# A change to a kernel

A Trainium2 kernel in raw Bass. Each change is traced through the code before it is run; then its result is given, and at the end why.

## The inputs

From the reference program:

~~~python
D_MODEL = 1024
BATCH = 1
SEQ = 128
DEPTH = 1
DEC_BATCH = 1
DEC_SEQ = 512
PAST_LEN = 128
GRID_W = 64
CONV_WIDTH = D_MODEL // 2
DN_HEADS = 4
DN_DK = (D_MODEL // 2) // DN_HEADS
DN_DV = (D_MODEL // 2) // DN_HEADS
DN_KEY = DN_HEADS * DN_DK
DN_VAL = DN_HEADS * DN_DV
CHUNK = 64
D_FF = 2816
N_MOD = 9
EPS = 1e-6
PROJ_DIM = 3 * CONV_WIDTH + 2 * DN_KEY + 2 * DN_VAL + 4 * DN_HEADS
SPLITS = [CONV_WIDTH, 2 * CONV_WIDTH, 3 * CONV_WIDTH,
          3 * CONV_WIDTH + 2 * DN_KEY + DN_VAL,
          3 * CONV_WIDTH + 2 * DN_KEY + 2 * DN_VAL]
kernel_name = "hybrid_conv_gdn_macaron_diffusion_step"
_drawn_inputs = setup_inputs
def setup_inputs(seed: int = 0) -> dict:
    key = jax.random.key(seed)
    ks = jax.random.split(key, 24)
    nrm = lambda k, shape, s: jax.random.normal(k, shape, jnp.float32) * s
    gain = lambda k, shape: 1.0 + 0.02 * jax.random.normal(k, shape, jnp.float32)
    dt = jnp.exp(jax.random.uniform(ks[15], (DEPTH, 2, DN_HEADS), jnp.float32,
                                    np.log(1e-3), np.log(1e-1)))
    return {
        "x_prompt": nrm(ks[0], (BATCH, SEQ, D_MODEL), 1.0),
        "x_sample": nrm(ks[1], (DEC_BATCH, DEC_SEQ, D_MODEL), 1.0),
        "state_dn_fwd": nrm(ks[2], (DEC_BATCH, DEPTH, DN_HEADS, DN_DK, DN_DV), 1.0),
        "state_dn_bwd": nrm(ks[3], (DEC_BATCH, DEPTH, DN_HEADS, DN_DK, DN_DV), 1.0),
        "c": nrm(ks[4], (DEC_BATCH, D_MODEL), 1.0),
        "c_ctx": nrm(ks[5], (D_MODEL,), 1.0),
        "w_ada": nrm(ks[6], (DEPTH, D_MODEL, N_MOD * D_MODEL), 0.5 * D_MODEL ** -0.5),
        "b_ada": nrm(ks[7], (DEPTH, N_MOD * D_MODEL), 0.02),
        "norm_ffn1": gain(ks[8], (DEPTH, D_MODEL)),
        "w_ffn1_in": nrm(ks[9], (DEPTH, D_MODEL, 2 * D_FF), D_MODEL ** -0.5),
        "w_ffn1_out": nrm(ks[10], (DEPTH, D_FF, D_MODEL), D_FF ** -0.5),
        "norm_mix": gain(ks[11], (DEPTH, D_MODEL)),
        "w_mix_in": nrm(ks[12], (DEPTH, D_MODEL, PROJ_DIM), D_MODEL ** -0.5),
        "conv_w": nrm(ks[13], (DEPTH, 3, CONV_WIDTH), 3 ** -0.5),
        "dn_conv_w": nrm(ks[14], (DEPTH, 3, 2 * DN_KEY + DN_VAL), 3 ** -0.5),
        "dn_a_log": jnp.log(jax.random.uniform(ks[16], (DEPTH, 2, DN_HEADS), jnp.float32, 1.0, 16.0)),
        "dn_dt_bias": dt + jnp.log(-jnp.expm1(-dt)),
        "dn_norm": gain(ks[17], (DEPTH, DN_DV)),
        "w_mix_out": nrm(ks[18], (DEPTH, CONV_WIDTH + DN_VAL, D_MODEL), (CONV_WIDTH + DN_VAL) ** -0.5),
        "norm_ffn2": gain(ks[19], (DEPTH, D_MODEL)),
        "w_ffn2_in": nrm(ks[20], (DEPTH, D_MODEL, 2 * D_FF), D_MODEL ** -0.5),
        "w_ffn2_out": nrm(ks[21], (DEPTH, D_FF, D_MODEL), D_FF ** -0.5),
        "norm_final": gain(ks[22], (D_MODEL,)),
    }
def setup_inputs(seed=0):
    import zlib
    import numpy as np
    out = dict(_drawn_inputs(seed))
    spreads = {}
    factors = {'state_dn_bwd': 2.887,
     'norm_ffn1': 8.0,
     'dn_norm': 64.0,
     'norm_ffn2': 21.738,
     'norm_final': 7.935}
    for name, (base, spread) in spreads.items():
        noise = np.random.default_rng([zlib.crc32(name.encode()), seed]).standard_normal(out[name].shape)
        drawn = base * np.exp(spread * noise) if base else spread * noise
        out[name] = __import__('jax').numpy.asarray(drawn.astype(out[name].dtype))
    for name, factor in factors.items():
        out[name] = (out[name] * factor).astype(out[name].dtype)
    return out
~~~

## The kernel

This version passes the check below. Parts that the changes do not touch are left out, as marked.

~~~python
from contextlib import ExitStack
import numpy as np
import concourse.bass as bass
from concourse import mybir
F32 = mybir.dt.float32
F32R = mybir.dt.float32r
BF16 = mybir.dt.bfloat16
ALU = mybir.AluOpType
ACT = mybir.ActivationFunctionType
P = 128
D = 1024
KD = D // P
TP, TS = 128, 512
T = TP + TS
TH = T // 2
NC = T // P
FF = 2816
CUT = 3
# ... lines 19 to 25 stand in the diff
CW = D // 2
QKV0 = 3 * CW
Z0 = QKV0 + 3 * CW
AB0 = Z0 + CW
NAB = 4 * HEADS
# ... lines 31 to 41 left out
U_F1I = 0
U_F1O = U_F1I + 2 * NP[0]
U_MI = U_F1O + 3 * KD
# ... lines 45 to 48 left out
U_IN, U_OUT = (U_F1I, U_F2I), (U_F1O, U_F2O)
A_F1I = 0
A_F1O = A_F1I + 2 * NP[0]
# ... lines 52 to 84 left out
def hybrid_layer(nc, x_prompt, x_sample, state_f, state_b, c, c_ctx, w_ada, b_ada, norm1, w1i, w1o, norm_mix,
# ... lines 86 to 88 left out
    with ctx:
        sem = lambda name: ctx.enter_context(nc.semaphore(name))
        place = {"at": 16512}
        def sb(name, shape, dt, at=None):
            size = int(np.prod(shape[1:])) * (2 if dt == BF16 else 4)
            if at is None:
                at = place["at"]
                place["at"] += (size + 31) // 32 * 32
            return nc.alloc_sbuf_tensor_at(name, shape, dt, offset=at)
        x = sb("x", [P, KD, T], F32)
        at_h = place["at"]
# ... lines 100 to 111 left out
        rinv = sb("rinv", [P, T + 2], F32)
        at_ssq = place["at"]
        ssq = sb("ssq", [P, T], F32)
        mod = sb("mod", [P, 9 * KD, 2], F32)
        gain = sb("gain", [P, 3, KD, 2], F32)
        gate = sb("gate", [P, 3, KD, 2], F32)
        vec = sb("vec", [P, NROWS], F32)
        bada = sb("bada", [P, 9 * KD], F32)
        ident = sb("ident", [P, P], F32)
        ones = sb("ones", [P, 1], F32)
# ... lines 122 to 129 stand in the diff
        xin = sb("xin", [P, NC, D], F32, at=at_g)
        xsq = sb("xsq", [P, NC, D], F32, at=at_g + 24 * KB)
        vrow = sb("vrow", [NROWS, P], F32, at=at_g + 20 * KB)
        brow = sb("brow", [9 * KD, P], F32, at=at_g + 20 * KB + 512)
        at_ada = at_g + (KF + 8) * 4 * T
        ADA = 4
        ada_w = sb("ada_w", [P, ADA, 2048], F32, at=at_ada)
# ... lines 137 to 142 stand in the diff
        yc = sb("yc", [P, 4, T], F32, at=at_g + 16 * B)
        ot = sb("ot", [P, HEADS, T], F32, at=at_g + 20 * B)
        wab = sb("wab", [P, KD, NAB], F32, at=at_g + 20 * B)
        wab_2 = sb("wab_2", [P, KD, 2, NAB], F32R, at=at_g + 20 * B + 512)
        abt = sb("abt", [2 * NAB, T + 2], F32, at=at_g + 20 * B + 1536)
# ... lines 148 to 170 left out
        for name, width in (("ab", NC * NAB), ("adt", 16)):
# ... lines 172 to 221 left out
        GB = KF * B
        g32 = sb("g32", [P, KF, T], F32, at=at_g)
        g2_lo = sb("g2_lo", [P, KF, T], F32R, at=at_g)
        g2_hi = sb("g2_hi", [P, KF, T], F32R, at=at_g + GB)
# ... lines 226 to 245 left out
        p1, u2, u3 = ssq[:, 0:TH], rinv[:, 0:TH], rinv[:, TH:T]
# ... lines 247 to 254 left out
        adap, adat = ps[6], ps[7]
        in_id, in_vec = sem("in_id"), sem("in_vec")
        in_x = [sem(n) for n in ("in_x0_wab", "in_x1_tri", "in_x2_lev", "in_x3_sf", "in_x4_sb")]
        in_wab, in_tri, in_lev = in_x[0:3]
        WAB_IN, TRI_IN, LEV_IN, S_IN = 16 + 16, 16 + 80, 16 + 48, 16 + 16
        pk_in, solved = sem("pk_in"), sem("solved")
        in_s = in_x[3:5]
        w_in = [sem(f"w_in{s}") for s in range(2)]
        hi_ready, lo_ready, mm_done = sem("hi_ready"), sem("lo_ready"), sem("mm_done")
# ... lines 264 to 269 stand in the diff
        hh_rdy, h_rdy, pb_rdy = sem("hh_rdy"), sem("h_rdy"), sem("pb_rdy")
        sa_rdy, gp_rdy, gh_rdy, g_rdy = sem("sa_rdy"), sem("gp_rdy"), sem("gh_rdy"), sem("g_rdy")
        x_upd = sem("x_upd")
        vsum, vhi, vlo = sem("vsum"), sem("vhi"), sem("vlo")
        r_in = [sem("r_in_even"), sem("r_in_odd")]
        sum_rdy, oh_rdy, op_rdy, pr_done = sem("sum_rdy"), sem("oh_rdy"), sem("op_rdy"), sem("pr_done")
        act_ev, dve_ev = sem("act_ev"), sem("dve_ev")
        dve_step = sem("dve_step")
        gain_rdy = sem("gain_rdy")
        def seq(engine):
            count = [0]
            def link(instruction):
                count[0] += 1
                instruction.then_inc(dve_step, 1)
                engine.wait_ge(dve_step, count[0])
            return link
        cv_rdy, qs_rdy, q2_rdy, ssm, ss_rdy, st_rdy, qn_rdy = (sem(n) for n in (
            "cv_rdy", "qs_rdy", "q2_rdy", "ssm", "ss_rdy", "st_rdy", "qn_rdy"))
        k_mm, u_read, kk_rdy = sem("k_mm"), sem("u_read"), sem("kk_rdy")
        cc_rdy, u_rdy, uc_rdy, y_rdy, z_rdy = (sem(n) for n in ("cc_rdy", "u_rdy", "uc_rdy", "y_rdy", "z_rdy"))
        wab_h, wab_rdy, ab_mm, ab_ev = (sem(n) for n in (
            "wab_h", "wab_rdy", "ab_mm", "ab_ev"))
        tok_tr, tok_evA, tok_evB = sem("tok_tr"), sem("tok_evA"), sem("tok_evB")
        act_g, dve_g, gsum = sem("act_g"), sem("dve_g"), sem("gsum")
        pair = lambda n: [sem(f"{n}{d}") for d in range(2)]
        row_rdy, erow_rdy, rowm, dt_rdy, lt_rdy, qk_rdy = (pair(n) for n in (
            "row_rdy", "erow_rdy", "rowm", "dt_rdy", "lt_rdy", "qk_rdy"))
        x_mm, xm_rdy, tr_mm, tt_mm, t_rdy, lev_rdy = (sem(n) for n in (
# ... lines 298 to 300 left out
        re_rdy, rc_rdy, eq_rdy, e_rdy, wa_rdy, wc_rdy, ls_rdy = (sem(n) for n in (
            "re_rdy", "rc_rdy", "eq_rdy", "e_rdy", "wa_rdy", "wc_rdy", "ls_rdy"))
        in_sel, st_sel, SEL_ST = pair("in_sel"), sem("st_sel"), 16 * 8
        st_lt, in_lt = sem("st_lt"), sem("in_lt")
# ... lines 305 to 307 left out
        osq_rdy, oq_rdy, osum, ort_rdy, orr_rdy, oz_rdy, ob_mm, on_rdy, yh_rdy, yl_rdy = (sem(n) for n in (
            "osq_rdy", "oq_rdy", "osum", "ort_rdy", "orr_rdy", "oz_rdy", "ob_mm", "on_rdy", "yh_rdy", "yl_rdy"))
        xg_rdy, y_tr, y_ev, y_fin, out_done = (sem(n) for n in (
# ... lines 311 to 319 left out
        SA0 = (0, NP[0])
# ... lines 321 to 340 left out
        def solved_part(b, part, d):
            m, size = 16 * chunks_of(b), P * HEADS * BS * chunks_of(b)
            src = x_of[b] if (part == 0) == (d == 1) else sub["xt"]
# ... lines 344 to 352 left out
        def _(sp):
            for t in range(NC):
                src = x_prompt[0] if t == 0 else x_sample[0, (t - 1) * P:t * P, :]
                sp.dma_start(xin[:, t, :], src).then_inc(in_x[t], 16)
            def load_w(u, slot, src, kt, wait=True):
                if wait:
                    sp.wait_ge(lo_ready, u - 1)
                sp.dma_start(w_raw[:, slot, 0:kt * P].rearrange("p (k f) -> p k f", k=kt),
                             src).then_inc(w_in[slot], 16)
            ada_v = w_ada[0].rearrange("(k p) f -> p k f", p=P)
            def load_ada(n, s, k, col, width):
                if not (isinstance(n, int) and n < ADA):
                    sp.wait_ge(ada_mm, n - ADA + 1)
                sp.dma_start(ada_w[:, s, 0:width], ada_v[:, k, bass.ds(col, width)]).then_inc(ada_in[s], 16)
            def load_half(n, j, col):
                if n >= ADA:
                    sp.wait_ge(ada_mm, n - ADA + 1)
                sp.dma_start(ada_w[:, n % ADA, :].rearrange("p (k f) -> p k f", k=2),
                             ada_v[:, 2 * j:2 * j + 2, col:col + D]).then_inc(ada_in[n % ADA], 16)
            def load_quarter(n, j, col):
                sp.dma_start(ada_w[:, n, :].rearrange("p (k f) -> p k f", k=4),
                             ada_v[:, 4 * j:4 * j + 4, col:col + 512]).then_inc(ada_in[n], 16)
            w_in_v = [w[0].rearrange("(k p) f -> p k f", p=P) for w in (w1i, w2i)]
            w_out_v = [w[0].rearrange("(k p) f -> p k f", p=P) for w in (w1o, w2o)]
            for j in range(2):
                load_quarter(j, j, D)
            for u in range(2):
                load_w(u, u, w_in_v[0][:, :, u * FF:u * FF + P], KD, wait=False)
            for j in range(2):
                load_quarter(2 + j, j, D + 512)
            for j in range(4):
                load_half(4 + j, j, 0)
            def load_in(i):
# ... lines 386 to 399 stand in the diff
                        k0, k1 = KO[q % 3]
                        load_w(u0 + 6 * jj + q, q % 2, src[:, k0:k1, bass.ds(2 * P * jj + P * (q // 3), P)], k1 - k0)
            def load_pair(f, s, q, cols):
                for b in range(2):
                    dst = raw_of(f, s, q)[:, b, :].rearrange("p (k f) -> p k f", k=KD)
                    sp.dma_start(dst, w_in_v[f][:, :, cols(b)]).then_inc(r_in[q], 16)
            pair_cols = lambda i: lambda b: slice(P * i + b * FF, P * i + b * FF + P)
            def load_pairs(f):
                sp.wait_ge(mm_done, U_OUT[f])
                load_pair(f, S0[f] + 1, 1, pair_cols(NP[f] + 1))
                with sp.Fori(S0[f] // 2 + 1, SE[f] // 2) as r:
                    for q in range(2):
# ... lines 412 to 421 stand in the diff
                i, d = divmod(g, 2)
                n = step(PREPARED[i], d)
                if d == 1 and i % 2 == 0:
                    for e in range(0 if i else 1, 2):
# ... lines 426 to 444 left out
            def unpack(b):
                sp.wait_ge(solved, b + 1)
                for part in (0, 2) if b == 0 else range(4):
                    for d in range(2):
                        dst, src = solved_part(b, part, d)
                        sp.dma_start(dst, src).then_inc(st_sel, 16)
# ... lines 451 to 548 left out
            for t in range(NC):
                sp.wait_ge(*((y_fin, 1), (y_ev, KD + 1), (y_fin, 2), (y_ev, KD + 3), (y_fin, 3))[t])
                dst = y_prompt[0] if t == 0 else y_sample[0, (t - 1) * P:t * P, :]
                sp.dma_start(dst, yo[:, t, :]).then_inc(out_done, 16)
            sp.wait_ge(out_done, 16 * NC + 32)
        @block.tensor
        def _(pe):
            def unit(u, slot, kt, hi, lo, a_slot, start=True, stop=True, k0=0, h_wait=None, wide=True,
# ... lines 557 to 601 left out
            pe.transpose(ps[0][:, P:P + 9 * KD], brow[:, :], ident[0:9 * KD, 0:9 * KD]).then_inc(vec_tr, 1)
            for t in range(2, NC):
                turn_x(t)
            def ada_step(n, k):
                pe.wait_ge(ada_in[n % ADA], 16 * (n // ADA + 1))
                for g in range(4):
                    last = pe.matmul(adap[32 * g:32 * g + 32, 0:512], ccol[:, k, :],
                                     ada_w[:, n % ADA, g * 512:(g + 1) * 512], start=k == 0, stop=k == KD - 1)
                last.then_inc(ada_mm, 1)
            def half_step(n, j):
                pe.wait_ge(ada_in[n % ADA], 16 * (n // ADA + 1))
                for k in range(2 * j, 2 * j + 2):
                    for g in range(4):
                        at = D * (k % 2) + g * 256
                        last = pe.matmul(adap[32 * g:32 * g + 32, 0:256], ccol[:, k, :], ada_w[:, n % ADA, at:at + 256],
                                         start=k == 0, stop=k == KD - 1)
                last.then_inc(ada_mm, 1)
            def quarter_step(n, j):
                pe.wait_ge(ada_in[n], 16)
                for k in range(4 * j, 4 * j + 4):
                    for g in range(4):
                        at = 512 * (k % 4) + g * P
# ... lines 624 to 636 stand in the diff
            ada_turn(0, 1)
            pe.wait_ge(x_ev, 2 * NC)
            spread(0)
            quarter_step(2, 0)
            def first_pair():
# ... lines 642 to 649 left out
                between = {0: lambda: quarter_step(3, 1), 1: lambda: ada_turn(1, 1), 5: lambda: half_step(4, 0),
                           6: lambda: half_step(5, 1), 7: lambda: half_step(6, 2)}
# ... lines 652 to 659 left out
                ada_turn(2, 2)
                pe.wait_ge(gain_rdy, 3)
# ... lines 662 to 672 left out
            def swiglu_in(i, u0, a0, after=(lambda: None, lambda: None)):
                for b in range(2):
                    acc_wait(a0 // 2 + i, b)
                    unit(u0 + 2 * i + b, b, KD, h_hi, h_lo, b)
                    after[b]()
            def ada_steps(s, half):
# ... lines 679 to 694 stand in the diff
                for k in range(4):
                    wh, wl = (t[:, k * P:k * P + P] for t in w[0:2])
                    for n, (a, m) in enumerate(((wh, v[0]), (wh, v[1]), (wl, v[0]))):
                        last = pe.matmul(to, a, m[:, k, :], start=not again and k == 0 and n == 0, stop=k == 3 and n == 2,
                                         skip_group_check=again)
                last.then_inc(pr_done, 1)
            def seven(f, s, q):
                X, Y, Z, W = xyzw[q]
                T1, T2, T3, T4 = (V[f][n] for n in ("T1", "T2", "T3", "T4"))
                first = isinstance(s, int) and s == S0[f]
                early = isinstance(s, int) and s < S0[f] + 2
                if early:
                    acc_wait(A_OUT[f] // 2 - 2 + (1 if first else 2), 0)
                    pe.wait_ge(*tl_rdy(f, 4 if first else 6))
                else:
                    pe.wait_ge(*c11_rdy(s - 2))
                product(s, 0, X, A11, b11_g if first else B11)
# ... lines 712 to 714 left out
                if early:
                    acc_wait(A_OUT[f] // 2 - 2 + (1 if first else 2), 1)
# ... lines 717 to 732 left out
            def strassen(f):
# ... lines 734 to 736 left out
                with pe.Fori(S0[f] // 2 + 1, SE[f] // 2) as r:
                    for q in range(2):
                        seven(f, 2 * r + q, q)
            def banks_free(f):
                def wait(j):
                    if j == 0:
                        pe.wait_ge(*c11_rdy(SE[f] - 1))
                        pe.wait_ge(*u2_rdy(SE[f] - 1))
                    elif j == 1:
                        pe.wait_ge(*c21_rdy(SE[f] - 1))
                        pe.wait_ge(*c12_rdy(SE[f] - 1))
                return wait
            strassen(0)
            def swiglu_out(u0, a0, g0, g_hi, g_lo, before=lambda j: None, after=lambda j: None, upto=KD):
                for j in range(upto):
                    s = j % 2
                    before(j)
                    acc_wait(a0 // 2 + j // 2, s)
                    for b, (k0, k1) in enumerate(KO):
# ... lines 756 to 762 stand in the diff
                    pe.wait_ge(qn_rdy, NC)
                    pe.wait_ge(dve_g, 2)
                else:
                    pe.wait_ge(dt_rdy[d], n)
                for h in range(HEADS):
                    last = pe.matmul(hs(ps[4 + d], h), gsm["gc"][:, d, PREPARED[n], h:h + 1].to_broadcast([P, P]),
                                     ident[:, :], start=h == 0, stop=True, is_transpose=True, skip_group_check=True)
                last.then_inc(row_rdy[d], 1)
            def mask_row(n, d):
                if n > 0:
                    pe.wait_ge(erow_rdy[d], n)
                pe.matmul(ps[4 + d][:, :], identb[:, :], negb[:, d:d + 1, :].to_broadcast([P, HEADS, P]),
# ... lines 775 to 972 left out
            for n in range(-1, NC):
                nx, more = n + 1, n < NC - 1
# ... lines 975 to 1076 left out
            def turned(j):
                pe.wait_ge(xg_rdy, j + 1)
                if j > 0:
                    pe.wait_ge(y_ev, j)
                turn_y(j)
# ... lines 1082 to 1111 left out
        def _(act):
# ... lines 1113 to 1118 left out
            act.dma_start(ident[:, :], consts[:, C_ID:C_ID + P]).then_inc(in_id, 16)
# ... lines 1120 to 1134 left out
            nc.scalar.activation(vec[:, :], ps[0][:, 0:NROWS], ACT.Copy).then_inc(vec_rdy, 1)
            nc.scalar.activation(bada[:, :], ps[0][:, P:P + 9 * KD], ACT.Copy).then_inc(vec_rdy, 1)
            act.wait_ge(misc_set, 5)
            act.wait_ge(sq_rdy, NC)
            nc.scalar.activation(rms[:, :], rms[:, :], ACT.Sqrt, bias=eps[:, :], scale=1.0 / D).then_inc(rt_rdy, 1)
            act.wait_ge(vec_rdy, 2)
            nc.scalar.activation(ccol[:, :, 0:2], vec[:, 0:16].rearrange("p (i k) -> p k i", i=2), ACT.Silu
                                 ).then_inc(vec_rdy, 1)
            def square(n, k, wait, to=None, t0=0, t1=T):
                act.wait_ge(*wait)
                if n > KD + 1:
# ... lines 1146 to 1156 stand in the diff
                                     ).then_inc(rt_rdy, 1)
            def spread_out(m):
                act.wait_ge(sum_mm, 2 * m + 1)
# ... lines 1160 to 1166 stand in the diff
                last.then_inc(hh_rdy, 1)
            ada_out(0, P)
            for u in range(2):
                split_hi(u, u, KD, 0, first=True)
            for k in range(4):
                gained_hi(0, k)
            ada_out(1, P)
# ... lines 1174 to 1176 left out
            ada_out(2, 256)
# ... lines 1178 to 1182 left out
            def swiglu_in(i, u0, a0, i0, between=lambda: None):
                if not (isinstance(i, int) and i == 0):
                    split_hi(u0 + 2 * i + 1, 1, KD, u0 // 2 + i)
                split_hi(u0 + 2 * i + 2, 0, KD, u0 // 2 + i + 1)
                between()
                gate_in(i, a0, i0)
            def split_out(u0, q):
                k0, k1 = KO[q % 3] if q < 3 * KD or u0 == U_F2O else (0, KD)
                split_hi(u0 + q, q % 2, k1 - k0, (u0 + q) // 2)
            def normed(f, k):
                act.wait_ge(*n_rdy(f, k))
                for i, t0, t1 in GROUPS:
                    last = nc.scalar.activation(hf[:, k, t0:t1], xn[k % 2][:, t0:t1], ACT.Identity,
                                                scale=gain[:, 2 * f, k, i:i + 1], bias=mod[:, 6 * KD * f + k, i:i + 1])
                last.then_inc(vhi, 1)
            def part_hi(f, i, v, src):
                if i < 4:
                    act.wait_ge(*tsum(f, i))
                nc.scalar.activation(v[0][:, :, :], src, ACT.Copy).then_inc(vhi, 1)
# ... lines 1202 to 1214 left out
            def operand_hi(s, p, w, src):
                nc.scalar.activation(w[0][:, :], src, ACT.Copy).then_inc(oh_rdy, 1)
# ... lines 1217 to 1232 left out
            def seven(f, s, q, prep=True, before_c11=lambda: None):
                X, Y, Z, W = xyzw[q]
                first = isinstance(s, int) and s == S0[f]
# ... lines 1236 to 1241 left out
                nc.scalar.activation(p1, X, ACT.Copy).then_inc(act_ev, 1)
                hi_last(f, s, q, ((mm_done, U_OUT[f]),) * 2 if first else ((pr_done, 7 * s - 1), (pr_done, 7 * s)))
                if first:
                    part_hi(f, 5, B21, hf[:, 4:KD, 0:TH])
                    part_hi(f, 6, B22, hf[:, 4:KD, TH:T])
                    for i in range(2):
                        act.wait_ge(*tl_rdy(f, 4))
                        nc.scalar.activation(B11[i][:, :, :], b11_g[i][:, :, :].bitcast(F32), ACT.Copy).then_inc(vhi, 1)
# ... lines 1250 to 1257 left out
            def halve_hi(f, k):
                last = 7 * (SE[f] - 1)
                act.wait_ge(pr_done, last + (6 if k >= 12 else ((2, 4, 3), (2, 3, 4))[f][k // 4]))
                if k >= 20:
                    act.wait_ge(op_rdy, 7 * SE[f])
                act.wait_ge(*g_made(f, k))
                nc.scalar.activation(g2_hi[:, k, :], g32[:, k, :], ACT.Copy).then_inc(gh_rdy, 1)
            def strassen(f):
# ... lines 1266 to 1273 left out
                def out_early():
                    act.wait_ge(pr_done, 7 * SE[f] - 6)
                    split_out(U_OUT[f], 0)
                    for k in range(0, 6):
                        halve_hi(f, k)
                seven(f, SE[f] - 1, 1, prep=False, before_c11=out_early)
                halve_hi(f, 6)
                halve_hi(f, 7)
                act.wait_ge(pr_done, 7 * SE[f] - 1)
                split_out(U_OUT[f], 1)
                halve_hi(f, 8)
                act.wait_ge(*c12_rdy(SE[f] - 1))
                nc.scalar.activation(c12, c12, ACT.Silu).then_inc(act_ev, 1)
                for k in range(9, 17):
                    halve_hi(f, k)
                split_out(U_OUT[f], 2)
# ... lines 1290 to 1308 stand in the diff
                        split_out(u0, 3 * j + 2)
                    if j < KD - 1 or more:
                        split_out(u0, 3 * j + 3)
            def after_ffn1(j):
# ... lines 1313 to 1319 stand in the diff
            split_hi(U_MI + 2, 0, KD, U_MI // 2 + 1)
            spread_out(1)
            split_hi(U_MI + 3, 1, KD, U_MI // 2 + 1)
            flat = lambda t: t[:, :, :].rearrange("p h j -> p (h j)")
# ... lines 1324 to 1327 left out
            def tok(t):
# ... lines 1329 to 1333 left out
                nc.scalar.activation(ktok[:, t, :], ps[4 if t < 2 else 1][:, :], ACT.Copy).then_inc(tok_evA, 1)
            def x_out(n, m):
# ... lines 1336 to 1338 left out
                nc.scalar.activation(flat(Xm), ps[6 if n == 0 and m < 2 else 3][:, :], ACT.Copy).then_inc(xm_rdy, 1)
            def t_out(n, m):
                act.wait_ge(tt_mm, 2 * n + m + 1)
                nc.scalar.activation(flat(Tm), ps[0][:, :], ACT.Copy).then_inc(t_rdy, 1)
            def rows_on(n):
# ... lines 1344 to 1347 left out
                for i, dst in ((2, re_of(n, 1)), (3, rc_of(n, 1))):
                    nc.scalar.activation(flat(dst), flat(Re[0]), ACT.Identity, scale=rows[:, i:i + 1]).then_inc(eq_rdy, 1)
# ... lines 1350 to 1353 left out
            for n in range(28):
                evicted = (acc_free[n % 2], A_MI // 2 + n // 2 + 1)
                if n == 4:
                    act.wait_ge(in_wab, WAB_IN)
                    nc.scalar.activation(wab_2[:, :, 0, :], wab[:, :, :], ACT.Copy).then_inc(wab_h, 1)
# ... lines 1359 to 1371 left out
                if n == 25:
                    act.wait_ge(solved, 1)
                    for part in (1, 3):
                        for d in range(2):
                            dst, src = solved_part(0, part, d)
                            act.dma_start(dst, src).then_inc(st_sel, 16)
# ... lines 1378 to 1590 left out
        def _(dve):
            link = seq(dve)
            def split_lo(u, slot, kt):
                dve.wait_ge(hi_ready, u + 1)
                nc.vector.tensor_tensor(w_lo[:, slot, 0:kt * P], w_raw[:, slot, 0:kt * P],
                                        w_hi[:, slot, 0:kt * P].bitcast(F32), ALU.subtract).then_inc(lo_ready, 1)
# ... lines 1597 to 1601 left out
            for n in range(2 * NC):
                dve.wait_ge(x_tr, n + 1)
                t, k0 = n // 2, 4 * (n % 2)
                nc.vector.tensor_copy(x[:, k0:k0 + 4, t * P:t * P + P], ps[2 + n % 4][:, :].rearrange(
                    "p (k f) -> p k f", k=4)).then_inc(x_ev, 1)
            def ada_cols(n, base, blocks):
                dve.wait_ge(ada_tr, n + 1)
                if n == 0:
                    dve.wait_ge(vec_rdy, 2)
                for b in range(blocks):
                    src = adat[:, b * P:b * P + P].rearrange("p (g i) -> p g i", i=32)
                    for i in range(2):
                        lo = base + b
                        last = nc.vector.tensor_tensor(
                            mod[:, bass.ds(lo, 4, blocks), i], src[:, :, i], bada[:, bass.ds(lo, 4, blocks)], ALU.add)
                last.then_inc(mod_rdy, 1)
            def gains(m, k0=0, k1=KD):
                row = (R_N1, R_NM, R_N2)[m]
                for i in range(2):
                    last = nc.vector.scalar_tensor_tensor(
                        out=gain[:, m, k0:k1, i], in0=mod[:, (3 * m + 1) * KD + k0:(3 * m + 1) * KD + k1, i], scalar=1.0,
                        in1=vec[:, row + k0:row + k1], op0=ALU.add, op1=ALU.mult)
                return last
            def add_squares(m, k, t0=0, t1=T):
                dve.wait_ge(sq_rdy, NC + KD * (m - 1) + k + 1)
                src = (sa, pn)[k % 2][:, t0:t1]
# ... lines 1628 to 1635 left out
            def shift_columns(m):
                sh = mod[:, 3 * m * KD:(3 * m + 1) * KD, :]
                link(nc.vector.tensor_copy(h_hi[:, :, T:T + 2], sh))
                return nc.vector.tensor_tensor(h_lo[:, :, T:T + 2], sh, h_hi[:, :, T:T + 2].bitcast(F32), ALU.subtract)
# ... lines 1640 to 1675 left out
            def split_out(u0, q):
                k0, k1 = KO[q % 3] if q < 3 * KD or u0 == U_F2O else (0, KD)
                split_lo(u0 + q, q % 2, k1 - k0)
            def normed(f, k):
                if k > 1:
                    dve.wait_ge(*hf_rdy(f, k - 2))
                nc.vector.tensor_tensor(xn[k % 2][:, :], x[:, k, :], rinv[:, 0:T], ALU.mult).then_inc(vsum, 1)
            def gate_first(f, i):
                dve.wait_ge(acc_free[1], A_IN[f] // 2 + i + 1)
                dve.wait_ge(sa_rdy, i + (SA0[f] + 1))
                dst = g32[:, i, :] if isinstance(i, int) else g32[:, bass.ds(i, 1), :].rearrange("p a t -> p (a t)")
# ... lines 1687 to 1712 left out
            def last_sum(f, s, q):
                ra = raw_of(f, s, q)[:, 0, :]
                dve.wait_ge(sum_rdy, 4 * s + 3)
                if not (isinstance(s, int) and s == S0[f]):
                    dve.wait_ge(op_rdy, 7 * s)
                nc.vector.tensor_tensor(S4f[:, :], ra[:, HW4:], S2[2][:, :], ALU.subtract).then_inc(sum_rdy, 1)
            def operand_lo(s, p, w, src):
                dve.wait_ge(oh_rdy, 7 * s + (p + 1))
                nc.vector.tensor_tensor(w[1][:, :], src, w[0][:, :].bitcast(F32), ALU.subtract).then_inc(op_rdy, 1)
            def gate_pair(f, s):
# ... lines 1723 to 1726 left out
                dst = g32[:, i, :] if isinstance(i, int) else g32[:, bass.ds(i, 1), :].rearrange("p a t -> p (a t)")
                nc.vector.tensor_tensor(dst, sa[:, 0:T], pn[:, 0:T], ALU.mult).then_inc(gp_rdy, 1)
            def seven(f, s, q, prep=True, before_c21=lambda: None):
                X, Y, Z, W = xyzw[q]
                raw = raw_of(f, s, q)
                first = isinstance(s, int) and s == S0[f]
                if not first:
                    dve.wait_ge(pr_done, 7 * s)
                    nc.vector.tensor_tensor(c12, u2, xyzw[1 - q][3], ALU.add).then_inc(dve_ev, 1)
# ... lines 1736 to 1745 left out
                nc.vector.tensor_tensor(u2, p1, Y, ALU.add).then_inc(dve_ev, 1)
# ... lines 1747 to 1751 left out
                nc.vector.tensor_tensor(u3, u2, Z, ALU.add).then_inc(dve_ev, 1)
# ... lines 1753 to 1758 left out
                nc.vector.tensor_tensor(c22, u3, W, ALU.add).then_inc(dve_ev, 1)
# ... lines 1760 to 1767 left out
                nc.vector.tensor_tensor(c21, u2, Z, ALU.add).then_inc(dve_ev, 1)
# ... lines 1769 to 1775 left out
            def strassen(f):
# ... lines 1777 to 1804 left out
                def out_early():
                    halve_lo(f, 0)
                    halve_lo(f, 1)
                    dve.wait_ge(pr_done, 7 * SE[f] - 2)
# ... lines 1809 to 1812 left out
                dve.wait_ge(pr_done, 7 * SE[f])
                nc.vector.tensor_tensor(c12, u2, xyzw[1][3], ALU.add).then_inc(dve_ev, 1)
                for k in range(4, 7):
                    halve_lo(f, k)
                gate_pair(f, SE[f] - 1)
                halve_lo(f, 7)
                split_out(U_OUT[f], 1)
                for k in range(8, 15):
                    halve_lo(f, k)
                split_out(U_OUT[f], 2)
                for k in range(15, KF):
                    halve_lo(f, k)
            def swiglu_in(i, between=lambda: None, mid=lambda: None):
                if i > 0:
                    split_lo(U_F1I + 2 * i + 1, 1, KD)
                unit_scaled(0, 2 * i, 0)
                mid()
                split_lo(U_F1I + 2 * i + 2, 0, KD)
# ... lines 1831 to 1859 stand in the diff
                        in1=x[:, j, t0:t0 + b1 - b0], op0=ALU.mult, op1=ALU.add)
# ... lines 1861 to 1881 stand in the diff
            split_lo(U_MI + 2, 0, KD)
            def taps(n):
                dve.wait_ge(cv_rdy, n + 1)
                tile = qkv_tile(n)
                before, after = (vec[:, R_DNC + 12 * w + tile:R_DNC + 12 * w + tile + 1] for w in (0, 2))
                for d, tap in ((1, before), (0, after)):
                    for g, t0, t1 in GROUPS:
                        ins = nc.vector.scalar_tensor_tensor(
                            out=cv[:, t0 + d:t1 - 1 + d], in0=cc[:, t0 + 1 - d:t1 - d], scalar=tap,
                            in1=cv[:, t0 + d:t1 - 1 + d], op0=ALU.mult, op1=ALU.add)
                    link(ins)
                dve.sem_inc(uc_rdy, 1)
            G = gsm
            def gates_first():
# ... lines 1896 to 1898 left out
                link(nc.vector.tensor_copy(G["ab"][:, :], ps[6][:, 0:NC * NAB]))
# ... lines 1900 to 1906 left out
                for d in range(2):
                    nc.vector.tensor_scalar(G["t3"][:, d], ab4[:, 2 * d + 1], -1.0, None, ALU.mult).then_inc(ab_ev, 1)
# ... lines 1909 to 1932 left out
            def prepare(i, d):
# ... lines 1934 to 1946 left out
                nc.vector.tensor_tensor(flat(QKp[d]), ps[7][:, :], flat(DT[d]), ALU.mult).then_inc(qk_rdy[d], 1)
                if d == 1 and i % 2 == 0:
                    for e in range(2):
                        dve.wait_ge(lt_rdy[e], i + 1)
                    if i == 0:
                        nc.vector.tensor_tensor(flat(LTp[1]), flat(LTp[1]), flat(LTp[0]), ALU.add).then_inc(ls_rdy, 1)
                    else:
                        for e in range(2):
                            nc.vector.tensor_tensor(flat(LTp[e]), flat(LTp[e]), flat(LTp[3 - e]), ALU.add).then_inc(ls_rdy, 1)
            def sub_start(b):
# ... lines 1957 to 1963 left out
                nc.vector.tensor_tensor(neg[half:P, :, :], u[half:P, :, :].rearrange("p a b -> p b a"),
                                        mask[half:P, :, :], ALU.mult).then_inc(u_read, 1)
# ... lines 1966 to 1987 left out
            def update(n, m):
                dve.wait_ge(tr_mm, 3 * n + m + 1)
                for i, (dst, rdy) in enumerate(((re_of(n, m), re_rdy), (rc_of(n, m), rc_rdy))):
# ... lines 1991 to 1994 left out
                    nc.vector.scalar_tensor_tensor(out=flat(dst), in0=ps[7][:, :], scalar=rows[:, 2 * m + i:2 * m + i + 1],
                                                   in1=flat(dst), op0=ALU.mult, op1=ALU.add).then_inc(rdy, 1)
            def rows_add(n):
                dve.wait_ge(rc_rdy, 2 * n + 1)
                for i, dst in enumerate((re_of(n, 1), rc_of(n, 1))):
                    dve.wait_ge(eq_rdy, 2 * n + i + 1)
                    nc.vector.scalar_tensor_tensor(out=flat(dst), in0=flat(Rc[0]), scalar=rows[:, 3 - i:4 - i],
                                                   in1=flat(dst), op0=ALU.mult, op1=ALU.add).then_inc(e_rdy, 1)
# ... lines 2003 to 2145 left out
            def o_out(n, d):
                c0 = chunk(n, d)
                dve.wait_ge(o_mm[d], n + 1)
                dst = ot[:, :, c0 * P:c0 * P + P]
# ... lines 2150 to 2152 left out
            for n in range(-1, NC):
                nx, more = n + 1, n < NC - 1
# ... lines 2155 to 2301 left out
        def _(pool):
# ... lines 2303 to 2318 left out
            def expand(dst, n, i):
                src = sel[:, n % 2, i, :].rearrange("p (h a c) -> p h a c", h=HEADS, a=1)
# ... lines 2321 to 2398 left out
~~~

## The check

Each version is built for the chip and then run in the instruction-level simulator with its race detector on. The run must end, and the outputs must be finite and agree with the reference within bounds. A version can fail by a data race, a semaphore race, a deadlock, NaN or inf, wrong values, a read of memory that it has not written, or a refusal by the build. The simulator fills memory that was never written with NaN and refuses most reads of bytes that still belong to an earlier tile.

## Change 1, to the kernel above

~~~diff
--- before.py
+++ after.py
@@ -19,7 +19,7 @@
 TCUT = CUT * P
 KF = FF // P
 KO = ((0, 8), (8, 15), (15, 22))
-NP = (10, 4)
+NP = (8, 4)
 S0 = (0, KF - NP[0])
 SE = (S0[1], S0[1] + KF - NP[1])
 HEADS = 4
@@ -122,8 +122,10 @@
         eps = sb("eps", [P, 1], F32)
         eps_o = sb("eps_o", [P, 1], F32)
         rms = sb("rms", [P, NC], F32)
+        ones_t = ones[:, 0:1].to_broadcast([P, P])
+        silu_c = sb("silu_c", [P, KD, 2], F32)
+        pick = sb("pick", [P, 33], F32)
         assert place["at"] <= 229344, place["at"]
-        ones_t = ones[:, 0:1].to_broadcast([P, P])
         KB = 1024
         def raw_of(f, s, q):
             return w_first[f] if isinstance(s, int) and s == S0[f] else (w_raw, w_more)[q]
@@ -137,6 +139,9 @@
         ada_r = sb("ada_r", [P, 512], F32, at=at_ada + ADA * 8 * KB)
         ccol = sb("ccol", [P, KD, 32], F32, at=at_ada + ADA * 8 * KB + 2048)
         assert at_ada + ADA * 8 * KB + 2048 + 1024 <= at_g + 2 * KF * 4 * T
+        cw_acc = sb("cw_acc", [P, 2, D], F32, at=at_h + 4 * 4 * (T + 2))
+        cw_raw = sb("cw_raw", [P, 2, D], F32, at=at_h + 4 * (KD + 4) * (T + 2))
+        cw_r = rinv
         B = 4 * T
         qkv = sb("qkv", [P, 12, T], F32, at=at_g)
         zs = sb("zs", [P, 4, T], F32, at=at_g + 12 * B)
@@ -264,6 +269,7 @@
         acc_free = [sem(f"acc_free{s}") for s in range(2)]
         ada_in = [sem(f"ada_in{s}") for s in range(ADA)]
         ada_mm, ada_row, ada_tr, mod_rdy = sem("ada_mm"), sem("ada_row"), sem("ada_tr"), sem("mod_rdy")
+        cw_in, ac_rdy = [sem("cw_in0"), sem("cw_in1")], sem("ac_rdy")
         misc_set, vec_tr, vec_rdy = sem("misc_set"), sem("vec_tr"), sem("vec_rdy")
         x_tr, x_ev = sem("x_tr"), sem("x_ev")
         sq_rdy, ssq_rdy, sum_mm, rt_rdy, r_rdy = (sem(n) for n in ("sq_rdy", "ssq_rdy", "sum_mm", "rt_rdy", "r_rdy"))
@@ -386,14 +392,32 @@
                 for b in range(2):
                     load_w(2 * i + b, b, w_in_v[0][:, :, P * i + b * FF:P * i + b * FF + P], KD)
             load_in(1)
-            for s in range(3):
+            for s in range(2):
                 for half in range(2):
                     for k in range(4):
                         load_ada(8 * s + (8 + 4 * half + k), k, 4 * half + k, 2 * D * s + 2 * D, 2 * D)
                     load_in(2 * s + half + 2)
             for j in range(4):
-                load_half(32 + j, j, 8 * D)
-            load_in(8)
+                load_half(24 + j, j, 6 * D)
+            load_in(NP[0] - 2)
+            def load_columns(n):
+                if n > 1:
+                    sp.wait_ge(ac_rdy, 2 * n - 2)
+                sp.dma_start(cw_raw[:, n % 2, :], ada_v[:, n % KD, (7 + n // KD) * D:(8 + n // KD) * D]
+                             ).then_inc(cw_in[n % 2], 16)
+            def load_out_columns(u0, src):
+                for q in range(3 * KD):
+                    k0, k1 = KO[q % 3]
+                    load_w(u0 + q, q % 2, src[:, k0:k1, P * (q // 3):P * (q // 3) + P], k1 - k0)
+                    if q == 2:
+                        sp.wait_ge(op_rdy, 7 * SE[0])
+                        load_columns(0)
+                        load_columns(1)
+                    j, b = divmod(q, 3)
+                    first = 4 * (j - 2)
+                    for n in {0: (first + 2,), 1: (first + 3, first + 4), 2: (first + 5,)}[b]:
+                        if 2 <= n < 2 * KD:
+                            load_columns(n)
             def load_out(u0, src):
                 with sp.Fori(0, KD // 2) as jj:
                     for q in range(6):
@@ -412,10 +436,10 @@
                         sp.wait_ge(op_rdy, 14 * r + (7 * q - 8))
                         load_pair(f, None, q, lambda b: bass.ds(2 * P * r + (P * (NP[f] - S0[f] + q) + b * FF), P))
                 sp.wait_ge(op_rdy, 7 * (SE[f] - 2) + 6)
-                load_out(U_OUT[f], w_out_v[f])
+                (load_out if f else load_out_columns)(U_OUT[f], w_out_v[f])
             sp.wait_ge(*hf_rdy(0, KD - 1))
             load_pair(0, S0[0], 0, pair_cols(NP[0]))
-            load_in(9)
+            load_in(NP[0] - 1)
             load_pairs(0)
             w_mi_v = w_mi[0].rearrange("(k p) f -> p k f", p=P)
             def prep_store(g):
@@ -624,13 +648,20 @@
                         last = pe.matmul(adap[32 * g:32 * g + 32, 0:P], ccol[:, k, :], ada_w[:, n, at:at + P],
                                          start=k == 0, stop=k == KD - 1)
                 last.then_inc(ada_mm, 1)
-            def ada_turn(n, blocks):
+            def ada_turn(n, blocks, src=ada_r):
                 pe.wait_ge(ada_row, n + 1)
                 if n > 0:
                     pe.wait_ge(mod_rdy, n)
                 for b in range(blocks):
-                    last = pe.transpose(adat[:, b * P:b * P + P], ada_r[:, b * P:b * P + P], ident[:, :])
+                    last = pe.transpose(adat[:, b * P:b * P + P], src[:, b * P:b * P + P], ident[:, :])
                 last.then_inc(ada_tr, 1)
+            def column_rows(c):
+                pe.wait_ge(ac_rdy, 2 * KD * (c + 1))
+                for i in range(2):
+                    for g in range(4):
+                        last = pe.matmul(adap[32 * g:32 * g + 32, 0:256], pick[:, 1 - i:33 - i],
+                                         cw_acc[:, i, g * 256:(g + 1) * 256], start=i == 0, stop=i == 1)
+                last.then_inc(ada_mm, 1)
             pe.wait_ge(vec_rdy, 3)
             for j in range(2):
                 quarter_step(j, j)
@@ -679,16 +710,16 @@
                 for k in range(2):
                     yield lambda k=k: [ada_step(8 * s + (8 + 4 * half + q), 4 * half + q) for q in (2 * k, 2 * k + 1)]
             first_pair()
-            for s in range(3):
+            for s in range(2):
                 for half in range(2):
                     one, two = ada_steps(s, half)
                     if s > 0 and half == 0:
                         swiglu_in(2 * s + half + 1, U_F1I, A_F1I, (lambda s=s, one=one: (ada_turn(s + 2, 4), one()), two))
                     else:
                         swiglu_in(2 * s + half + 1, U_F1I, A_F1I, (one, two))
-            swiglu_in(7, U_F1I, A_F1I, (lambda: (ada_turn(5, 4), [half_step(32 + j, j) for j in range(4)]),
-                                        lambda: ada_turn(6, 2)))
-            for i in range(8, NP[0]):
+            swiglu_in(5, U_F1I, A_F1I, (lambda: (ada_turn(4, 4), [half_step(24 + j, j) for j in range(4)]),
+                                        lambda: ada_turn(5, 2)))
+            for i in range(6, NP[0]):
                 swiglu_in(i, U_F1I, A_F1I)
             def product(s, p, to, w, v, again=False):
                 pe.wait_ge(op_rdy, 7 * s + (p + 1))
@@ -756,7 +787,9 @@
                         unit(u0 + 3 * j + b, (3 * j + b) % 2, k1 - k0, g_hi, g_lo, s, start=b == 0, stop=b == 2, k0=k0,
                              h_wait=(lambda k, k0=k0: (g_rdy, g0 + k0 + k + 1)) if j == 0 else None, wide=False)
                     after(j)
-            swiglu_out(U_F1O, A_F1O, 0, g2_hi, g2_lo, banks_free(0))
+            behind = {2: lambda: column_rows(0), 3: lambda: ada_turn(6, 2, cw_r),
+                      4: lambda: column_rows(1), 5: lambda: ada_turn(7, 2, cw_r)}
+            swiglu_out(U_F1O, A_F1O, 0, g2_hi, g2_lo, banks_free(0), lambda j: behind[j]() if j in behind else None)
             hs = lambda t, h: t[:, h * P:h * P + P]
             def row(n, d):
                 if n == 0:
@@ -1146,11 +1179,11 @@
                     act.wait_ge(ssq_rdy, n - KD - 1)
                 to = (sa, pn)[k % 2] if to is None else to
                 nc.scalar.activation(to[:, t0:t1], x[:, k, t0:t1], ACT.Square).then_inc(sq_rdy, 1)
-            def ada_out(n, width):
-                act.wait_ge(ada_mm, (2, 4, 8, 16, 24, 32, 36)[n])
+            def ada_out(n, width, dst=ada_r):
+                act.wait_ge(ada_mm, (2, 4, 8, 16, 24, 28, 29, 30)[n])
                 if n > 0:
                     act.wait_ge(ada_tr, n)
-                nc.scalar.activation(ada_r[:, 0:width], adap[:, 0:width], ACT.Copy).then_inc(ada_row, 1)
+                nc.scalar.activation(dst[:, 0:width], adap[:, 0:width], ACT.Copy).then_inc(ada_row, 1)
             def root(m):
                 act.wait_ge(sum_mm, 2 * m)
                 nc.scalar.activation(rms[:, :], ps[5][:, 2 * P:2 * P + NC], ACT.Sqrt, bias=eps[:, :], scale=1.0 / D
@@ -1160,7 +1193,7 @@
                 nc.scalar.activation(rinv[:, 0:4 * P], ps[4][:, :], ACT.Copy)
                 nc.scalar.activation(rinv[:, 4 * P:T], ps[5][:, 0:P], ACT.Copy).then_inc(r_rdy, 1)
             def gained_hi(m, k):
-                act.wait_ge(gain_rdy, 1 + k // 4 if m == 0 else 4)
+                act.wait_ge(gain_rdy, 1 + k // 4 if m == 0 else 3 + m)
                 for i, t0, t1 in GROUPS:
                     last = nc.scalar.activation(h_hi[:, k, t0:t1], x[:, k, t0:t1], ACT.Identity,
                                                 scale=gain[:, m, k, i:i + 1])
@@ -1290,19 +1323,20 @@
                 for k in range(17, KF):
                     halve_hi(f, k)
             swiglu_in(0, U_F1I, A_F1I, SA0[0])
-            for i in range(1, 6):
+            for i in range(1, 4):
                 swiglu_in(i, U_F1I, A_F1I, SA0[0])
-                if i % 2 == 0:
-                    ada_out(i // 2 + 2, 512)
-            swiglu_in(6, U_F1I, A_F1I, SA0[0], lambda: [normed(0, k) for k in range(4)])
-            ada_out(5, 512)
-            swiglu_in(7, U_F1I, A_F1I, SA0[0], lambda: [normed(0, k) for k in range(4, KD)])
-            ada_out(6, 256)
+                if i == 2:
+                    ada_out(3, 512)
+            swiglu_in(4, U_F1I, A_F1I, SA0[0], lambda: [normed(0, k) for k in range(4)])
+            ada_out(4, 512)
+            swiglu_in(5, U_F1I, A_F1I, SA0[0], lambda: [normed(0, k) for k in range(4, KD)])
+            ada_out(5, 256)
             strassen(0)
-            def swiglu_out(u0, n0, more, x0, after, skip=0, upto=KD):
+            def swiglu_out(u0, n0, more, x0, after, skip=0, upto=KD, turned=lambda j: None):
                 for j in range(upto):
                     if j >= skip:
                         split_out(u0, 3 * j + 1)
+                    turned(j)
                     if j > 0:
                         after(j - 1)
                     if j >= skip:
@@ -1313,7 +1347,8 @@
                 act.wait_ge(x_upd, j + 1)
                 gained_hi(1, j)
                 square(KD + j, j, (x_upd, j + 1))
-            swiglu_out(U_F1O, KD, True, 0, after_ffn1, skip=1)
+            rows_out = {3: lambda: ada_out(6, 256, cw_r), 5: lambda: ada_out(7, 256, cw_r)}
+            swiglu_out(U_F1O, KD, True, 0, after_ffn1, skip=1, turned=lambda j: rows_out[j]() if j in rows_out else None)
             split_hi(U_MI + 1, 1, KD, (U_MI + 1) // 2)
             after_ffn1(KD - 1)
             root(1)
@@ -1831,29 +1866,30 @@
                 between()
                 unit_scaled(0, 2 * i + 1, 1)
                 gate_first(0, i)
-            for i in range(6):
-                if i in (3, 5):
-                    swiglu_in(i, mid=lambda: ada_cols(i // 2 + 2, 16 * (i // 2), 4))
-                else:
-                    swiglu_in(i)
-            swiglu_in(6, lambda: [normed(0, k) for k in range(4)])
-            swiglu_in(7, lambda: [normed(0, k) for k in range(4, KD)], mid=lambda: ada_cols(5, 48, 4))
-            split_lo(U_F1I + 17, 1, KD)
-            ada_cols(6, 64, 2)
-            dve.wait_ge(mod_rdy, 7)
+            def gates(m):
+                return nc.vector.tensor_scalar(gate[:, m, :, :], mod[:, (3 * m + 2) * KD:(3 * m + 3) * KD, :],
+                                               1.0 if m == 1 else 0.5, None, ALU.mult)
+            def column_tools():
+                link(nc.vector.memset(pick[:, :], 0.0))
+                nc.vector.memset(pick[:, 1:2], 1.0)
+                dve.wait_ge(vec_rdy, 3)
+                link(nc.vector.tensor_copy(silu_c[:, :, :], ccol[:, :, 0:2]))
+            for i in range(3):
+                swiglu_in(i, column_tools if i == 0 else lambda: None)
+            swiglu_in(3, mid=lambda: ada_cols(3, 16, 4))
+            swiglu_in(4, lambda: [normed(0, k) for k in range(4)])
+            swiglu_in(5, lambda: [normed(0, k) for k in range(4, KD)], mid=lambda: ada_cols(4, 32, 4))
+            split_lo(U_F1I + 2 * NP[0] - 3, 1, KD)
+            ada_cols(5, 48, 2)
+            dve.wait_ge(mod_rdy, 6)
             gains(1)
-            gains(2)
-            for m in range(3):
-                last = nc.vector.tensor_scalar(gate[:, m, :, :], mod[:, (3 * m + 2) * KD:(3 * m + 3) * KD, :],
-                                               1.0 if m == 1 else 0.5, None, ALU.mult)
-            last.then_inc(gain_rdy, 1)
+            gates(0)
+            gates(1).then_inc(gain_rdy, 1)
             strassen(0)
-            dve.wait_ge(gain_rdy, 4)
-            link(shift_columns(1))
             def residual(m, j, done, a_slot, n):
                 dve.wait_ge(mm_done, done)
                 if j == 0:
-                    dve.wait_ge(gain_rdy, 4)
+                    dve.wait_ge(gain_rdy, 5 if m == 2 else 4)
                 for bnk, b0, b1, i, t0 in PIECES:
                     last = nc.vector.scalar_tensor_tensor(
                         out=x[:, j, t0:t0 + b1 - b0], in0=acc[a_slot][bnk][:, b0:b1], scalar=gate[:, m, j, i:i + 1],
@@ -1861,21 +1897,51 @@
                 last.then_inc(x_upd, 1)
                 dve.wait_ge(x_upd, n + 1)
                 dve.sem_inc(acc_free[a_slot % 2], 1)
-            def swiglu_out(u0, m, x0, more, after, skip=0, upto=KD):
+            def swiglu_out(u0, m, x0, more, after, skip=0, upto=KD, aside=lambda j, b: None):
                 for j in range(upto):
                     if j >= skip:
                         split_out(u0, 3 * j + 1)
+                    aside(j, 0)
                     if j > 0:
                         after(j - 1)
                     if j >= skip:
                         split_out(u0, 3 * j + 2)
+                    aside(j, 1)
                     if j < KD - 1 or more:
                         split_out(u0, 3 * j + 3)
+                    aside(j, 2)
                     residual(m, j, u0 + 3 * j + 3, j % 2, x0 + j)
             def after_ffn1(j):
                 gained_lo(1, j)
                 add_squares(1, j)
-            swiglu_out(U_F1O, 0, 0, True, after_ffn1, skip=1)
+            def column_sum(n, i):
+                c, k = divmod(n, KD)
+                if i == 0:
+                    dve.wait_ge(cw_in[n % 2], 16 * (n // 2) + 16)
+                if k == 0:
+                    if c > 0:
+                        dve.wait_ge(ada_mm, 28 + c)
+                    nc.vector.tensor_scalar(cw_acc[:, i, :], cw_raw[:, n % 2, :], silu_c[:, k, i:i + 1], None, ALU.mult
+                                            ).then_inc(ac_rdy, 1)
+                else:
+                    dve.wait_ge(ac_rdy, 2 * n + i - 1)
+                    nc.vector.scalar_tensor_tensor(out=cw_acc[:, i, :], in0=cw_raw[:, n % 2, :],
+                                                   scalar=silu_c[:, k, i:i + 1], in1=cw_acc[:, i, :],
+                                                   op0=ALU.mult, op1=ALU.add).then_inc(ac_rdy, 1)
+            def columns(j, b):
+                if j == 4 and b == 0:
+                    ada_cols(6, 56, 2)
+                if j == 6 and b == 0:
+                    ada_cols(7, 64, 2)
+                    dve.wait_ge(mod_rdy, 8)
+                    gains(2)
+                    gates(2).then_inc(gain_rdy, 1)
+                    link(shift_columns(1))
+                if 1 <= j <= 4:
+                    for n in ((0,), (1, 2), (3,))[b]:
+                        for i in range(2):
+                            column_sum(4 * j - 4 + n, i)
+            swiglu_out(U_F1O, 0, 0, True, after_ffn1, skip=1, aside=columns)
             split_lo(U_MI + 1, 1, KD)
             after_ffn1(KD - 1)
             invert(1)
~~~

### Trace

1. The diff, hunk by hunk.
- `NP` goes from (10, 4) to (8, 4). S0 becomes (0, 14), SE (14, 32), U_F1O 16 and U_MI 40.
- `silu_c` takes 64 bytes and `pick` 132, padded to 160. `ones_t` moves up.
- `cw_acc` is placed in h_hi, `cw_raw` in h_lo, and `cw_r` is rinv. Semaphores `cw_in` and `ac_rdy` are new.
- SP: two ada rounds instead of three, a half load at 6D, and 16 column loads placed between the ffn1 output weights.
- PE: `column_rows`, a `src` for `ada_turn`, and `behind`.
- ACT: new ada_mm thresholds, ada_out(6) and ada_out(7) into rinv, and gained_hi waiting on 3 + m.
- DVE: `column_tools`, `column_sum`, and gains, gates and shift_columns spread out.

2. Does the pair split stay consistent? SP loads pairs 1, then 2, 3, 4, 5, then 6, and 7 after `hf_rdy`. With pair 0, loaded before them, that is NP[0] = 8 pairs. PE runs 1..4, 5, then 6 and 7. DVE swiglu_in(5) splits units 11 and 12, and `U_F1I + 2 * NP[0] - 3` is 13. The Strassen loop covers s = 2..13 after the first two, with last q = 1. S0[1] = 14 is even, so the slot parity of the second half is kept. The first strips inside both strassen bodies are in omitted lines.

3. Ada counts. Quarters give ada_mm 4, halves 8, the two rounds 16 and 24, half_step(24..27) 28, and the two column_rows 29 and 30. The table `(2, 4, 8, 16, 24, 28, 29, 30)` matches. half_step(24) waits `ada_in[0]` for 112; that slot has had six earlier loads, at n = 0, 4, 8, 12, 16 and 20. ACT runs ada_out(3) after i = 2, and PE ada_turn(3) follows unit 6. ada_out(4) follows i = 4, and ada_turn(4) is in PE pair 5 before the half steps. ada_out(5) follows ACT pair 5, whose gate needs only unit 10, already issued before PE's second callback. No cycle.

4. Which mod columns exist when used? Rounds fill 16..31 and 32..47, and the half fills 48..55. gains(1) reads 32..39, gates(0) 16..23, gates(1) 40..47, all behind `dve.wait_ge(mod_rdy, 6)`. normed(0) uses 0..7 and gain 0, which are older. ada_cols(6, 56, 2) and ada_cols(7, 64, 2) fill 56..71. gains(2) and gates(2) come after mod_rdy 8. gain_rdy 4 is still the first gate for m = 1, and 5 covers `residual` for m = 2.

5. Who writes the new tiles? `pick` is cleared, linked, then column 1 is set to 1. `pick[:, 1 - i:33 - i]` gives 1:33 for i = 0, with a one in output row 0, and 0:32 for i = 1, with a one in row 1. `silu_c` copies ccol after vec_rdy 3. The second memset has no increment of its own; the linked copy and all ac_rdy increments follow it on DVE, whose queue is strict FIFO. PE reads only after ac_rdy 16.

6. Addresses. (T + 2) * 4 = 2568. `cw_acc` starts at at_h + 10272, which is h_hi k = 4, and ends at 18464, inside h_hi's 20544. `cw_raw` starts at 30816, which is h_lo k = 4 if h_lo follows h_hi; that declaration is omitted. It ends at 39008, below 41088.

7. Can a column load hit memory still in use by Strassen? SP waits `op_rdy` 98 before loads 0 and 1. That closes operand sources, the same event that releases raw weights in `load_pairs`; it does not close operands that PE still reads in the last products. Which tile lies in h_lo k 4..7 then is in omitted lines, so no fault can be shown. `cw_acc` is safe whatever lay there: its first write is at DVE j = 1, after residual(0) waited mm_done 19, behind every PE product.

8. column_sum by hand. n = 0 writes ac_rdy 1 and 2. n = 1, i = 0 waits 1, i = 1 waits 2; each is the previous operation on that accumulator. n = 8 waits ada_mm 29, so column_rows(0) has read the old sums. n = 15 ends at 32. Load n waits 2n - 2: load 2 waits 2, load 15 waits 28, exactly the end of the slot's last reader. `cw_in[n % 2]` waits 16 for n = 0 and 128 for n = 15, with one load in flight per semaphore.

9. Does the load order deadlock? At j = 1 DVE splits unit 4 and sums column 0. SP at q = 6 waits lo of unit 4, then ac_rdy 2, and loads column 2. After split 5, q = 7 proceeds. Column 1 releases load 3 and column 2 releases load 4, while column 3 needs only load 3. Split 6 needs the q = 6 weights, already issued. Middle: at j = 3 column 8 is used; it was loaded at q = 10, behind lo of unit 8 and ac_rdy 14, both from DVE j = 2. Last: load 15 sits at q = 16, behind lo of unit 14, which precedes aside(4, 1); column 15 is summed in aside(4, 2). No wait turns back. At q = 2 the weights are issued before the op_rdy wait, so strassen's last split is not starved.

10. PE against ACT and DVE. column_rows(0) after j = 2 needs ac_rdy 16, reached at DVE j = 2 before residual(2). ACT's ada_out(6) at j = 3 needs ada_mm 29, which asks nothing of unit 9 or later. PE's ada_turn(6) after j = 3 then has ada_row 7. DVE reads it at j = 4. column_rows(1) follows j = 4 with ac_rdy 32; ada_out(7) is ACT j = 5; ada_turn(7) is after PE j = 5 with mod_rdy 7; DVE takes it at j = 6. Closed.

11. Banks. adap and adat are ps[6] and ps[7]. If Strassen used them, `banks_free(0)` waits for c11, u2, c21 and c12 at j = 0 and 1, before column_rows(0). column_rows(1) follows ada_turn(6), which waited for ACT's read. In each quadrant the start=True matmul is followed by its own stop=True partner, but is any other group open in the same bank × quadrant? The four g groups are in different quadrants, which the Trainium skill (PSUM) calls independent. 128 rows of 256 columns are written, so neither the copy nor the transposes read unset data.

12. rinv is u2 and u3 in Strassen. The last u2 read is the final c12 add on DVE, before the column sums that lead to ada_mm 29. The second write waits ada_tr 7. The next use as rinv is after the loop.

13. Reuse of h. gained_hi(1, 4) runs at ACT j = 5 after ada_out(7) waited ada_mm 30, so cw_acc is dead. gained_lo(1, 4) follows column 15 on DVE. shift_columns(1) is now at j = 6; the first mix reader on PE comes after unit 21 of the output phase, whose lo_ready is incremented after the linked shift. Columns T:T+2 are therefore set before the read.

14. Space: 224 bytes of growth; the total cannot be formed. `scalar_tensor_tensor` and `tensor_scalar` have SBUF operands starting at partition 0, so both are legal, as is the F32 matmul with M = 32.

15. No printed line gives a fault. The riskiest new access is the first load into cw_raw, which only `op_rdy` 98 guards against hidden tiles; next is gained_hi over cw_acc, closed by `act.wait_ge(ada_mm, 30)`. The forecast is a pass, with the omitted layout and strassen heads as the remaining risk.

Verdict before the run: it passes the check (chance of passing: 77 in 100).

### Result

The version passed the check. It also gave the right result on a Trainium2 chip.

## Why change 1 passed

A near version failed with a data race:

~~~text
RaceCondition: Single-core race (core 0)
WRITE(h_lo_51) without proper synchronization with prior op WRITE(cw_raw_79) that updates cw_in0 to 16, but this WRITE only waited on cw_in0 >= 0. The prior op is SDMA packets on HWDGE queue of SP (qSPDynamicHW) engines 0,1,2,3,4,5,6,7,8,9,10,11,12,13,14,15 (#80 on engine 0).
Prior Instruction I-389 :  SP DMACopy wait:S[op_rdy]>=98 out=[dt.float32@cw_raw_79_set:[[2048, 128], [1, 1024]]] in=[dt.float32@in_w_ada_set+7168:[[9216, 128], [1, 1024]]] queue=qSPDynamicHW mode=Copy oob_is_err=True cce_op=AluOpType.bypass single_packet=False ant_dge_precooked=True  update:S[cw_in0]+=16
[cut]
~~~

From that version to this one:

~~~diff
--- before.py
+++ after.py
@@ -1887,6 +1887,4 @@
             gates(1).then_inc(gain_rdy, 1)
             strassen(0)
-            dve.wait_ge(gain_rdy, 4)
-            link(shift_columns(1))
             def residual(m, j, done, a_slot, n):
                 dve.wait_ge(mm_done, done)
@@ -1939,4 +1937,5 @@
                     gains(2)
                     gates(2).then_inc(gain_rdy, 1)
+                    link(shift_columns(1))
                 if 1 <= j <= 4:
                     for n in ((0,), (1, 2), (3,))[b]:
~~~

The most fragile place is the overlay of `cw_acc` and `cw_raw` on h. `cw_raw` starts 30816 bytes past `at_h`, which is h_lo k = 4 if h_lo follows h_hi; its slot 0 runs to 34912. Columns `T:T + 2` of k = 4 lie at 33376 to 33384, inside that slot, and `shift_columns` writes those columns for every k.

The near version ran `link(shift_columns(1))` straight after `strassen(0)`, behind `dve.wait_ge(gain_rdy, 4)`. SP's load 0, I-389, waits `op_rdy` 98. DVE had not yet waited on `cw_in0`, so nothing ordered its h_lo write with that DMA. The message names this pair of tensors and the wait `cw_in0 >= 0`.

Here the call stands in `columns` at j = 6. All sixteen columns are summed by j = 4, behind `dve.wait_ge(cw_in[n % 2], 16 * (n // 2) + 16)`, which reaches 128 on both slots. For `cw_acc` over h_hi, `ada_cols(7, 64, 2)` waits for the transpose that follows ACT's wait on `ada_mm` 30. By the code the early order would also have let loads and sums overwrite the shift columns (not run).

The deciding rule, from the message and the code: a write over a DMA's destination must be ordered after that DMA's completion, for example by a prior wait on its semaphore.

The trace in hindsight. The forecast was right. Steps 8, 9 and 13 decided it: sums waited on `cw_in`, loads on `ac_rdy`, h reused afterwards. Step 13 placed `shift_columns(1)` at j = 6 but tested only its reader, never its own write over `cw_raw` and `cw_acc`, which is where the near version broke.

Step 15 is false in "which only `op_rdy` 98 guards": load 0 also stands behind the q = 2 `load_w`, which waits `lo_ready` 17. That needs unit 16's high part, which ACT makes after `pr_done` 92. Step 10 is false in "asks nothing of unit 9 or later": `ada_mm` 29 needs `ac_rdy` 16, which DVE reaches in `aside(2, 2)`, behind its split of unit 9. It does no harm, because ACT issues unit 9's high part at the end of j = 2, before `ada_out(6)`.

Steps 2, 7, 14 and 15 rested on left-out lines, and step 6 on the assumed place of h_lo. The simulator pass settles the doubt about the load over hidden tiles for the checker; the chip gave the right result.

To carry over. When scratch for DMA loads is laid over part of a live tile, list every writer of that part for the tile's next use, including small column writes across all k, and check that each comes after the waits on those DMAs' semaphores and after the scratch's last reader.
